# A change to a kernel

A Trainium2 kernel in raw Bass. Each change is traced through the code before it is run; then its result is given, and at the end why.

## The inputs

From the reference program:

~~~python
D_MODEL = 1024
BATCH = 1
SEQ = 512
DEPTH = 2
DEC_BATCH = 8
DEC_SEQ = 1
PAST_LEN = 256
PAGE_SIZE = 128
HEAD_DIM = 64
N_HEADS_A = D_MODEL // HEAD_DIM
N_HEADS_B = D_MODEL // HEAD_DIM
N_KV_B = N_HEADS_B // 4
DILATED = ((128, 1), (512, 4), (2048, 16))
N_DIL = len(DILATED)
BLOCK = 128
ROT_DIM = HEAD_DIM // 4
ROPE_THETA = 500000.0
N_GROUPS = 4
EXPERTS_PER_GROUP = 8
N_EXPERTS = N_GROUPS * EXPERTS_PER_GROUP
TOP_K = 2
D_EXPERT = D_MODEL // 4
N_A_LAYERS = DEPTH // 2
N_B_LAYERS = DEPTH - N_A_LAYERS
SB_BIAS_MIN = 2.0
SB_BIAS_MAX = 8.0
RMS_EPS = 1e-6
NEG_INF = -1e30
kernel_name = "yoco_stickbreak_dilated_hmoe_step"
~~~

The reference program's inputs, by name, type and shape:

~~~text
x_prompt: float32 [1, 512, 1024]
x_sample: float32 [8, 1, 1024]
cache_kv_a: float32 [1, 20, 128, 2, 16, 64]
cache_kv_b1: float32 [8, 128, 2, 4, 64]
cache_kv_b2: float32 [8, 256, 2, 4, 64]
cache_kv_b3: float32 [8, 256, 2, 4, 64]
page_table: int32 [8, 2]
g_attn: float32 [2, 1024]
g_ffn: float32 [2, 1024]
w_qkv_a: float32 [1, 1024, 3072]
w_o_a: float32 [1, 1024, 1024]
sb_bias: float32 [1, 16]
g_kv: float32 [1024]
w_kv_b: float32 [1024, 1536]
k_norm_b: float32 [3, 64]
w_q_b: float32 [1, 1024, 3072]
q_norm_b: float32 [1, 3, 64]
w_o_b: float32 [1, 1024, 1024]
w_router_group: float32 [2, 1024, 4]
b_router_group: float32 [2, 4]
w_router_expert: float32 [2, 1024, 32]
b_router_expert: float32 [2, 32]
w_gate: float32 [2, 32, 1024, 256]
w_up: float32 [2, 32, 1024, 256]
w_down: float32 [2, 32, 256, 1024]
~~~

## The kernel

This version passes the check below. Parts that the changes do not touch are left out, as marked.

~~~python
import math
from contextlib import ExitStack, contextmanager
import numpy as np
import concourse.bass as bass
from concourse import mybir
F32 = mybir.dt.float32
I32 = mybir.dt.int32
ALU = mybir.AluOpType
ACT = mybir.ActivationFunctionType
AX_X = mybir.AxisListType.X
ds = bass.ds
D = 1024
SEQ, DEC = 512, 8
# ... lines 14 to 16 left out
NT = len(TILES)
# ... lines 18 to 26 left out
NKV = NH // 4
# ... lines 28 to 59 left out
    half = HD // 8
# ... lines 61 to 120 left out
def build(nc, a, outs):
# ... lines 122 to 127 left out
    x_parked = nc.dram_tensor("x_parked", [DEC, D], F32, kind="Internal").ap()
    sum_rows = nc.dram_tensor("sum_rows", [2, SEQ, 2], F32, kind="Internal").ap()
    q_rows = nc.dram_tensor("q_rows", [NDIL, DEC, NKV, 4 * HD], F32, kind="Internal").ap()
    with ExitStack() as ctx:
        def sb(name, shape, dt=F32, to=ctx, side=None):
            return to.enter_context(nc.sbuf_tensor(name, shape, dt, side=side))
# ... lines 134 to 168 left out
        SQUARED = (NT - 2, NT - 1)
# ... lines 170 to 195 left out
        class Norm:
            count = 0
            def __init__(self, gains):
# ... lines 199 to 201 left out
                self.s_ms, self.s_rstd = (nc.alloc_semaphore(name=f"{n}{self.k}") for n in ("meansq_ready", "rstd_ready"))
# ... lines 203 to 206 left out
            def square(self, act, t, junk):
                rows = TILES[t][1]
                if t:
                    act.wait_ge(self.s_ms, t)
                elif self.k:
                    act.wait_ge(last_norm[0].s_rstd, NT)
                nc.scalar.activation(junk[0:rows, :], x[0:rows, t, :], ACT.Square, scale=D ** -0.5,
                                     accum_out=ss[0:rows, t:t + 1]).then_inc(self.s_ms, 1)
            def power(self, pool, t):
                rows = TILES[t][1]
                pool.wait_ge(self.s_ms, t + 1)
# ... lines 218 to 221 left out
        norm = first_norm = Norm([])
# ... lines 223 to 235 left out
                    pe.wait_ge(self.s_in[turn], 16 * len(pairs))
                if k >= 2:
                    pe.wait_ge(self.s_added, k - 1)
                for m in pairs:
                    last = nc.tensor.matmul(bank(at + n)[0:TILES[t][1], :], oT[:, m, 128 * t:128 * t + TILES[t][1]], self.w[m][:, 512 * n:512 * n + 512],
                                            start=(m == pairs[0]), stop=(m == pairs[-1]))
                last.then_inc(self.s_done, 1)
            def add(self, dve, turn, i, at=6):
                t, n = i // 2, i % 2
                dve.wait_ge(self.s_done, 2 * (NT - 1) * turn + i + 1)
                xh = x[0:TILES[t][1], t, 512 * n:512 * n + 512]
                nc.vector.tensor_tensor(xh, xh, bank(at + n)[0:TILES[t][1], :], ALU.add).then_inc(self.s_added, 1)
            def added(self, t):
                return self.total + 2 if t == NT - 1 else self.total - 2 * (NT - 1) + 2 * t + 2
        PIECE = 2 * D
        SHIFT = 64
        slots = sb("slots", [128, 12 * PIECE + SHIFT])
        apart = sb("apart", [128, 2, PIECE])
        RING = 22
# ... lines 255 to 261 stand in the diff
            return apart[:, i - APART[0]] if i in APART else slots[:, lo:lo + PIECE]
        def last_piece(i):
            return max(range(HOME.index(i), 3 * NE, RING))
        def piece(n):
            p, k = n // 6, n % 6
            return (2 * p + k // 2, k % 2) if k < 4 else (2 * p + k - 4, 2)
        def weight_rows(layer, e, k):
            name, t = (("w_gate", KT), ("w_up", KT), ("w_down", 2))[k]
            return a[name][layer, ds(e, 1)].rearrange("a (p t) f -> p (a t f)", t=t)
        s_gate_up_in = [nc.alloc_semaphore(name=f"gate_up_in{s}") for s in range(SIGNALS)]
        s_down_in = [nc.alloc_semaphore(name=f"down_in{s}") for s in range(SIGNALS)]
        def landed(layer, e, down):
            def counted(upto):
                return sum(32 if HOME[n % RING] in (GAINS, SPLIT) else 16 for n in range(3 * NE)
                           if piece(n)[0] <= upto and piece(n)[0] % SIGNALS == e % SIGNALS and (piece(n)[1] == 2) == down)
            return layer * counted(NE) + counted(e)
        def load_piece(eng, layer, n, dst):
            e, k = piece(n)
            sig = (s_down_in if k == 2 else s_gate_up_in)[e % SIGNALS]
            if len(dst) == 1:
                eng.dma_start(dst[0], weight_rows(layer, e, k)).then_inc(sig, 16)
            else:
                for half, part in enumerate(dst):
                    eng.dma_start(part, weight_rows(layer, e, k)[:, D * half:D * half + D]).then_inc(sig, 16)
        def load_first(eng, layer, homes):
            for i in homes:
                load_piece(eng, layer, HOME.index(i), [home(i)])
# ... lines 289 to 297 left out
        def unit_pieces(g):
            lo, hi = WB + g * KT * UW, WB + (g + 1) * KT * UW
            return [last_piece(i) for i in range(lo // PIECE, -(-hi // PIECE))]
# ... lines 301 to 321 left out
        EARLY_B = (ARENA + KT * TOK) // PIECE
        EARLY_A = DEC * NCH * D // PIECE
        vres = slots[:, 0:EARLY_A * PIECE].rearrange("p (u n) -> p u n", u=DEC * NCH)
# ... lines 325 to 331 left out
        work = slots[:, EARLY_A * PIECE:]
        wq_all = work[:, 0:KT * D].rearrange("p (n k c) -> p n k c", n=NPAIR, k=KT)
        gain_a = sb("gain_a", [128, KT], to=phA)
        last_norm[0] = norm
# ... lines 336 to 353 left out
        with ExitStack() as ph, nc.Block() as block:
# ... lines 355 to 362 left out
            osum, junk = oh_a[:, 0, :], flat(qkvT)[:, 0:D]
            kpast, qb = [vres[:, i, :] for i in range(3)], [vres[:, 3 + i, :] for i in range(QSLOTS)]
            qrow = vres[0:DEC, 5, :]
            prod = gain_row2
            ptf = sb("ptf", [128, 2, DEC * NCH], to=ph)
            zs = sb("zs", [128, NCH, DEC, NH], to=ph)
            spare = wA[:, 0].rearrange("p k n -> p (k n)")
            ws, sps = spare[:, 0:NCH * 128], spare[:, NCH * 128:2 * NCH * 128]
            ws32 = spare[:, 2 * NCH * 128:2 * NCH * 128 + NCH * DEC * 32].rearrange("p (c b h) -> p c b h", c=NCH, b=DEC)
            norm = Norm([a["g_ffn"][0]])
            s_idx = sem("row_index_ready")
# ... lines 374 to 377 left out
            xn, idle, junk0 = vres[:, 12:14, :], vres[:, 14, 0:640], vres[:, 15, :]
# ... lines 379 to 409 left out
            def _(sp):
# ... lines 411 to 465 left out
                norm.load(sp)
# ... lines 467 to 472 left out
                load_first(sp, 0, range(NHOME))
                load_first(sp, 0, APART)
# ... lines 475 to 477 left out
            def _(pe):
                def turn_in(t):
# ... lines 480 to 483 left out
                    for k in range(KT):
                        last = nc.tensor.transpose(turned_bank(t)[:, k, 0:rows], xn[0:rows, t % 2, k:D:KT], ident[0:rows, 0:rows])
                    last.then_inc(s_tp, 1)
                def project(m, n, halves=(0, 1)):
# ... lines 488 to 491 left out
                    for h in halves:
# ... lines 493 to 663 left out
            def _(act):
# ... lines 665 to 718 left out
                def square(t):
                    act.wait_ge(out_a.s_added, out_a.added(t))
                    norm.square(act, t, junk)
# ... lines 722 to 730 left out
            def _(dve):
                dve_do.on(dve)
                nc.vector.memset(idle, 0.0).then_inc(s_xn, 1)
                def scaled(t):
# ... lines 735 to 738 left out
                    nc.vector.tensor_scalar(xn[0:rows, t % 2, :], x[0:rows, t, :], rs[0:rows, t:t + 1], None, ALU.mult).then_inc(s_xn, 1)
# ... lines 740 to 760 left out
                nc.vector.tensor_copy(gidx[:, :, :], ptf[:, :, :]).then_inc(s_idx, 1)
# ... lines 762 to 772 left out
                def past_scores(u):
# ... lines 774 to 778 left out
                    nc.vector.tensor_tensor(prod[:, :], kpast[u % 3], qb[b % QSLOTS], ALU.mult).then_inc(s_e, 1)
                    dve.wait_ge(s_e, u + 1)
                    nc.vector.reduce_sum(zs[:, c, b, :], prod[:, :].rearrange("p (h e) -> p h e", e=HD), AX_X).then_inc(s_z, 1)
# ... lines 782 to 881 left out
            def _(pool):
# ... lines 883 to 888 left out
                pool.wait_ge(s_idx, 1)
# ... lines 890 to 930 left out
                    if n + 2 < NPAIR:
                        pool.wait_ge(s_a, 2 * n + 2)
                        mix_weights(n + 2)
                    next_keys(units_in(n, 1))
                    if 1 <= n < LAST - 1:
                        for u in (4 + 2 * n, 5 + 2 * n):
                            past(u, 1)
                    if n == LAST - 2:
                        pool.wait_ge(s_e, len(units))
                        for u in range(6):
                            past(u, 1)
                pool.drain()
                for t in range(NT - 2):
                    norm.power(pool, t)
                nc.clear_and_free_semaphores(first_sems + early_sems)
                pool_do.done()
        phA.close()
        ended.append(live.pop())
        def open_ring(sp, sems):
# ... lines 950 to 956 stand in the diff
            over_i = sb("over_i" + L, [1, NOVER + 1], I32, to=phM)
            early = (NHOME, EARLY_B)[layer]
            with ExitStack() as ph, nc.Block() as block:
                oT_flat = flat(oT)
# ... lines 961 to 971 stand in the diff
                over_w = [home(5), home(6), extra[0]]
                over_xT = extra[1][:, 0:D].rearrange("p (k c) -> p k c", k=KT)
                over_row = extra[1][:, D:2 * D]
                taken = [0, 0]
                def table(half, rows, *shape):
                    lo = taken[half]
                    taken[half] = lo + math.prod(shape)
                    assert taken[half] <= PIECE
                    dims = "abcd"[:len(shape)]
                    return scratch[0:rows, half, lo:taken[half]].rearrange(
                        f"p ({' '.join(dims)}) -> p {' '.join(dims)}", **dict(zip(dims, shape)))
                LAST = NE // 2 - 1
                def gate_up_of(w):
                    parts = len(w)
                    return [part.rearrange("p (k f) -> p k f", f=FE)[:, k, :] for part in w for k in range(KT // parts)]
                def down_of(w):
                    return [w[f][:, :] for f in range(2)] if len(w) == 2 else [w[0][:, D * f:D * f + D] for f in range(2)]
                lg = table(0, 128, NT, NG + NE)
                st = sb("st" + L, [128, 9, NT], to=ph)
                g4 = oT_flat[:, KT * SEQ:KT * SEQ + 3 * NT * NG].rearrange("p (i t g) -> p i t g", i=3, t=NT)
                el = table(0, 128, NT, NE)
                oh, picked = sb("oh" + L, [128, 2, NT, NE], to=ph), table(1, 128, NT, NE)
                tmp = table(0, 128, NT, NE)
                rank = sb("rank" + L, [128, NT * NE], to=ph)
                own = table(1, 128, 2, NT * NE)
                place = sb("place" + L, [128, 2 * NT], to=ph)
                at = table(0, 128, 2 * NT, CAP)
                who = table(0, 128, 2 * NT, 2, 2, NE // 2)
                idx = sb("idx" + L, [128, 2, NE // 2], I32, to=ph)
# ... lines 1001 to 1003 left out
                ovb = sb("ovb" + L, [128, NE + 1], to=ph)
                far = table(0, 128, NE)
                ovm = table(1, 1, NOVER, NE)
                ovf = sb("ovf" + L, [1, NOVER + 1], to=ph)
# ... lines 1008 to 1010 left out
                turn_mark = sb("turn_mark" + L, [1, 4], to=ph)
                oidx = sb("oidx" + L, [CAP, 2], I32, to=ph)
                sg = sb("sg" + L, [CAP, 2, FE], to=ph)
                h = sg
                hT = sb("hT" + L, [128, 2, 2, CAP], to=ph)
                PICKS = 13
                at_last, sel, sel_far = [extra[PICKS - NHOME][:, 128 * NT * i:128 * NT * (i + 1)] for i in range(3)]
# ... lines 1018 to 1020 left out
                kept = sb("kept" + L, [128, 2, 2, NT], to=ph)
                share = sb("share" + L, [128, 2, NT, 2], to=ph)
                s_xn, s_tp, s_ev, s_l, s_ex, s_gx, s_oh, s_rk, s_at, s_tab, s_idx, s_nv, s_ob, s_over = (
# ... lines 1024 to 1028 left out
                s_st = {t: lsem(f"xn_stored_from{t}") for t in (0, NT - 2)}
                s_xs = [lsem(f"xs_in{w}") for w in range(2)]
# ... lines 1031 to 1044 left out
                s_parked = lsem("x_samples_parked")
# ... lines 1046 to 1093 left out
                def all_down(eng):
                    all_stored(eng)
                    for q in range(2):
                        eng.wait_ge(s_dn[q], NE // 2)
                @contextmanager
                def further_blocks(eng, prologue=None, count=None, epilogue=None):
                    if count is None:
                        count = over_count(eng)
                    with eng.If(count > 0):
                        if prologue:
                            prologue()
                        with eng.Fori(0, count) as m:
                            yield m, count
                        if eng is nc.vector:
                            eng.wait_ge(o_free, count + 1)
                            nc.vector.memset(sg[:, 0, 0:1], 0.0).then_inc(s_end, 1)
                            eng.wait_ge(s_end, 1)
                        if epilogue:
                            epilogue()
                @block.sync
# ... lines 1114 to 1127 stand in the diff
                        sp.dma_start(xn_rows[128 * t:128 * t + rows, :], xn[t][0:rows, :]).then_inc(s_st[0 if t < NT - 2 else NT - 2], 16)
# ... lines 1129 to 1147 stand in the diff
                    def used(n):
                        e, k = piece(n)
                        if k == 2:
                            sp.wait_ge(s_dn[e % 2], e // 2 + 1)
                        else:
                            sp.wait_ge(s_gu[e % 2], e // 2 + 1)
                    for n in range(RING, PIECES):
                        used(n - RING)
                        load_piece(sp, layer, n, ring[n % RING])
                    if layer == 0:
                        sp.dma_start(gcol[:, :, :], a["unit_gains_b"]).then_inc(s_gcol, 16)
                        for n in unit_pieces(0):
                            used(n)
                        load_unit(sp, 0, 0)
                    used(last_piece(SPLIT))
                    sp.dma_start(x[0:DEC, NT - 1, :], x_parked).then_inc(s_back[layer][NT - 1], 16)
                    for i in range(ARENA // PIECE):
                        used(last_piece(i))
                    all_stored(sp)
                    rows_back(sp, layer, 0)
# ... lines 1168 to 1180 left out
                def _(pe):
# ... lines 1182 to 1229 left out
                    def tables(out, picks, values, width, halves=0):
                        for n, (k, t) in enumerate([(k, t) for k in range(2) for t in range(NT)]):
                            if halves and t == 0:
# ... lines 1233 to 1239 left out
                    tables(bank(7), at, [lambda rows, c, q=q: who[0:rows, c, q].rearrange("p s i -> p (s i)") for q in range(2)],
                           NE, halves=2).then_inc(s_tab, 1)
# ... lines 1242 to 1246 left out
                    pe.wait_ge(s_xs[0], 16)
                    for half in range(2):
                        turn_half(pe, xs, half, s_xt)
                    def experts(v):
# ... lines 1251 to 1257 left out
                        if v < LAST:
                            pe.wait_ge(s_xs[1 - b], 16 * (n + b) + 16)
                            for half in range(2):
                                turn_half(pe, xs if v else ysb, half, s_xt)
# ... lines 1262 to 1286 left out
                    with further_blocks(pe, over_tables) as (m, _):
                        pe.wait_ge(o_in, 48 * m + 48)
                        pe.wait_ge(s_xs[0], 16 * m + 16 * ROUNDS + 16)
                        for k in range(KT):
                            last = nc.tensor.matmul(bank(2)[:, CAP * k:CAP * k + CAP], xs[0:CAP, k:D:KT], ident[0:CAP, 0:CAP],
# ... lines 1292 to 1301 left out
                def _(act):
# ... lines 1303 to 1310 left out
                    if SQUARED[layer] == NT - 2:
                        norm.square(act, NT - 2, xn[NT - 2])
# ... lines 1313 to 1319 left out
                    norm.square(act, NT - 1, xn[NT - 1])
# ... lines 1321 to 1329 left out
                    def experts(v, n, b, last_pair=False, stored=None):
# ... lines 1331 to 1344 left out
                        for q in range(2):
                            act.wait_ge(s_dn[q], v + 1)
                            copy_y_left(y_last if last_pair else ysb, q).then_inc(s_ye[q], 1)
# ... lines 1348 to 1357 left out
                    with further_blocks(act) as (m, _):
# ... lines 1359 to 1365 left out
                        copy_y_left(ysb, 0).then_inc(o_ye, 1)
                @block.vector
                def _(dve):
# ... lines 1369 to 1394 left out
                    dve.wait_ge(norm.s_g, 16)
                    for t, rows in TILES:
                        dve.wait_ge(norm.s_rstd, t + 1)
                        V.scalar_tensor_tensor(out=xn[t][0:rows, :], in0=x[0:rows, t, :], scalar=rs[0:rows, t:t + 1],
                                               in1=norm.gb[0][0:rows, :], op0=ALU.mult, op1=ALU.mult).then_inc(s_xn, 1)
# ... lines 1400 to 1426 left out
                    V.tensor_scalar(idx[:, :, :].rearrange("p s i -> p (s i)"), bank(7)[:, 0:NE], float(NOROW), None, ALU.add).then_inc(s_idx, 1)
# ... lines 1428 to 1497 left out
                    def experts(v, b, stored=None):
# ... lines 1499 to 1506 left out
                        for q in range(2):
                            dve.wait_ge(s_dn[q], v + 1)
                            copy_y_right(y_last if v is LAST else ysb, q).then_inc(s_ye[q], 1)
# ... lines 1510 to 1527 left out
                    with further_blocks(dve, over_places, epilogue=add_far_rows) as (m, _):
# ... lines 1529 to 1534 left out
                        dve.wait_ge(o_dn, m + 2)
                        copy_y_right(ysb, 0).then_inc(o_ye, 1)
                @block.gpsimd
                def _(pool):
                    PAIRS = NE // 2
                    def rows_of(table, n, i):
                        return bass.IndirectOffsetOnAxis(ap=table[:, n, i:i + 1], axis=0)
                    def gather(v):
                        if v >= 2:
                            pool.wait_ge(s_xt, 2 * v if v > 2 else 2)
                        pool.indirect_dma_start(out=(ysb if v == 1 else xs)[:, :], out_offset=None, in_=xn_rows, in_offset=rows_of(idx, 0, v),
                                                bounds_check=TOK - 1, oob_is_err=False).then_inc(s_xs[v % 2], 16)
                    def scatter(v):
                        for q in range(2):
                            pool.wait_ge(s_ye[q], 2 * v + 3)
                        pool.indirect_dma_start(out=y_rows, out_offset=rows_of(idx, 1, v), in_=ysb[:, :], in_offset=None,
                                                bounds_check=2 * TOK - 1, oob_is_err=False).then_inc(s_yo[v % 2], 16)
                    pool_do.on(pool)
                    clear_ended()
                    for t in range(SQUARED[layer], NT):
# ... lines 1555 to 1565 stand in the diff
                    for v in range(PAIRS):
                        if v + 2 < PAIRS:
                            gather(v + 2)
                        elif v == PAIRS - 2:
                            count = over_count(pool)
                        if v < LAST:
                            scatter(v)
                    def over_rows_free():
                        all_down(pool)
                        for t in range(NT):
                            pool.wait_ge(s_back[layer][t], all_back(t))
                    with further_blocks(pool, over_rows_free, count) as (m, _):
                        def mark(n):
                            return nc.gpsimd.tensor_tensor(turn_mark[:, n:n + 1], turn_mark[:, 3:4], turn_mark[:, 3:4], ALU.mult)
                        pool.wait_ge(o_row, m + 1)
                        mark(0).then_inc(s_mark, 1)
                        pool.indirect_dma_start(out=xs[0:CAP, :], out_offset=None, in_=xn_rows,
                                                in_offset=bass.IndirectOffsetOnAxis(ap=oidx[:, 0:1], axis=0),
                                                bounds_check=TOK - 1, oob_is_err=False).then_inc(s_xs[0], 16)
                        pool.wait_ge(s_mark, 2 * m + 3)
                        pool.wait_ge(o_ye, 2 * m + 3)
                        mark(1).then_inc(s_mark, 1)
                        pool.indirect_dma_start(out=y_rows, out_offset=bass.IndirectOffsetOnAxis(ap=oidx[:, 1:2], axis=0),
                                                in_=ysb[0:CAP, :], in_offset=None,
# ... lines 1590 to 1593 left out
            last_norm[0] = norm
            if layer == 0:
                return
            with ExitStack() as ph, nc.Block() as block:
# ... lines 1598 to 1662 left out
                def _(dve):
# ... lines 1664 to 1671 left out
                    def near_summed(t, product):
                        dve.wait_ge(s_back[layer][t], 32)
                        dve.wait_ge(s_sum, product)
                        return V.scalar_tensor_tensor(out=near(t), in0=near(t), scalar=wts[:, 0, t:t + 1], in1=bank(2 * t, 2),
                                                      op0=ALU.mult, op1=ALU.add)
                    def joined(t):
                        dve.wait_ge(s_pool, SHARED.index(t) + 1)
                        return V.tensor_tensor(x[:, t, :], near(t), far(t), ALU.add)
                    weighed(0, 0).then_inc(s_x, 1)
                    dve.wait_ge(s_x, 1)
                    summed(0, 1).then_inc(s_cb, 1)
                    near_summed(1, 2).then_inc(s_x, 1)
                    dve.wait_ge(s_x, 2)
                    joined(1).then_inc(s_cb, 1)
                    near_summed(2, 3).then_inc(s_x, 1)
                    dve.wait_ge(s_x, 3)
                    joined(2).then_inc(s_cb, 1)
                    weighed(END, 0).then_inc(s_x, 1)
                    dve.wait_ge(s_x, 4)
# ... lines 1691 to 1697 stand in the diff
            PARTS = ((0, 1), (2, 3), (4, 5), (6,), (7,))
            def mixed(n):
                return n > 1 and n % NDIL > 0
            chunk0, mixed0 = [0], [0]
            for n in range(NDIL * NKV):
                chunk0.append(chunk0[-1] + (8 if mixed(n) else NT))
                mixed0.append(mixed0[-1] + (4 if mixed(n) else 0))
            arena, xT = slots[:, 0:ARENA], slots[:, ARENA:WB].rearrange("p (k m) -> p k m", k=KT)
            w_flat = wB[:, :, :, :].rearrange("p g k n -> p (g k n)")
            out_b = OutProjection("b", a["w_o_b"][0], [w_flat[:, D * m:D * m + D] for m in range(NPAIR)], (tuple(range(6)), (6, 7)))
            GIVEN = {(1, c): c for c in range(5)} | {(2, c): 5 + c for c in range(3)}
            late = sb("late_b", [128, DEC * 2 * NKV * HD], to=phB)
            past_k, past_v = (buf[:, 0:DEC * 2 * NKV * HD].rearrange("p (b i n) -> p b i n", b=DEC, i=2) for buf in (flat(xT), late))
            n1, n2 = PAST // 4 + 1, PAST // 16 + 1
            ranges = ((1, 0, n1), (2, n1, n1 + n2), (0, n1 + n2, S1ROWS))
            s_past = [sem(f"bs_past_{n}_in") for n in "kv"]
            live.append([])
            with ExitStack() as ph, nc.Block() as block:
                sc = [arena[:, 0:4096].rearrange("p (h b k) -> p h b k", h=4, b=4),
# ... lines 1717 to 1756 left out
                junk = flat(sq)[:, 0:D]
# ... lines 1758 to 1761 left out
                s_cb, s_xt, s_xc, s_gn, s_gain, s_xs, s_wm, s_ws, s_proj, s_ev, s_rope, s_kk = (
# ... lines 1763 to 1779 left out
                def _(sp):
# ... lines 1781 to 1813 left out
                            return src.rearrange("b s c h e -> s b c (h e)")[:, :, c, :]
                        sp.dma_start(dst[:, :, 0, :], rows("cache_kv_b1", 1)).then_inc(s_past[c], 16)
                        sp.dma_start(dst[0:n1 - 1, :, 1, :], rows("cache_kv_b2", 4)).then_inc(s_past[c], 16)
                        sp.dma_start(dst[n1:n1 + n2 - 1, :, 1, :], rows("cache_kv_b3", 16)).then_inc(s_past[c], 16)
                    load_unit(sp, 0, 1)
                    load_unit(sp, 0, 2)
                    sp.dma_start(masks[:, :], a["const"][:, NFIRST:]).then_inc(s_mask, 16)
                    sp.dma_start(gn[:, 0], a["k_norm_b"].partition_broadcast(128)).then_inc(s_gn, 16)
                    sp.dma_start(gn[:, 1], a["q_norm_b"][0].partition_broadcast(128)).then_inc(s_gn, 16)
                    load_router(sp, 1)
                    next_weights(1, 0)
                    next_weights(1, 1)
                    for j in range(NKV):
                        store_kv(j, 0)
                        store_kv(j, 1)
                        near_max(j)
                        if j < NKV - 1:
                            next_weights(j + 1, 2)
                        else:
# ... lines 1833 to 1838 stand in the diff
                        far_max(j)
                        for g in range(2):
                            if j < NKV - 2:
                                next_weights(j + 2, g)
                            elif j == NKV - 2:
                                sp.wait_ge(s_proj, chunk0[3 * (NKV - 1) + g + 1])
                                out_b.load(sp, 0, range(3 * g, 3 * g + 3))
                            far_sums(j, g)
                    for g in range(NDIL):
                        sp.wait_ge(s_kvo[g], 80 * NKV)
                @block.tensor
                def _(pe):
                    def turn_x(t, rows):
                        pe.wait_ge(s_xs, t + 1)
                        dst = bank(TURN_BANK[t], 2).rearrange("p (k m) -> p k m", k=KT)
                        for kt in range(KT):
                            last = nc.tensor.transpose(dst[:, kt, 0:rows], x_rows[t][0:rows, kt:D:KT], ident[0:rows, 0:rows])
                        last.then_inc(s_xt, 1)
                    def project(j, g, c, between=None):
# ... lines 1858 to 2014 left out
                    for j in range(NKV):
                        more = j < NKV - 1
                        def parts(*which):
                            for part in which if more else ():
                                mixed_part(3 * j + 4, part)
                        def ahead(u, c):
                            if u == 0:
                                project(j, 2, c)
                            elif more:
# ... lines 2024 to 2057 left out
                        if more:
# ... lines 2059 to 2063 left out
                        if not more:
# ... lines 2065 to 2096 left out
                def _(act):
# ... lines 2098 to 2110 left out
                    def scale_tokens(t):
                        rows = TILES[t][1]
                        act.wait_ge(s_cb, 3 * t + 3)
                        norm.square(act, t, junk)
                        if t == 0:
                            scale(0, 1, range(KT - 3, KT)).then_inc(s_ws, 1)
                        act.wait_ge(norm.s_rstd, t + 1)
                        nc.scalar.activation(x_rows[t][0:rows, :], x[0:rows, t, :], ACT.Copy, scale=rs[0:rows, t:t + 1]).then_inc(s_xs, 1)
# ... lines 2119 to 2190 left out
                def _(dve):
# ... lines 2192 to 2373 left out
                    for j in range(NKV):
                        more = j < NKV - 1
                        if j == 1:
                            scale_router(dve, 1)
                        def ahead(u, c):
                            if u == 0:
                                evict(j, 2, c)
                            elif more:
# ... lines 2382 to 2385 left out
                        def parts(*which):
                            for part in which if more else ():
# ... lines 2388 to 2396 left out
                        if more:
# ... lines 2398 to 2400 left out
                        if more:
# ... lines 2402 to 2417 left out
                        if more:
# ... lines 2419 to 2431 left out
                        if more:
# ... lines 2433 to 2451 left out
                        if not more:
# ... lines 2453 to 2455 left out
                def _(pool):
# ... lines 2457 to 2459 left out
                    for t in range(NT):
                        norm.power(pool, t)
# ... lines 2462 to 2473 left out
                        shape = [128, NT, 5]
                        pool_do(P.tensor_tensor(ss, ss, C("eps64").unsqueeze(2).to_broadcast(shape), ALU.add))
                        pool_do(P.tensor_tensor(ss, ss, C("mhalf").unsqueeze(2).to_broadcast(shape), ALU.pow))
                        k4 = kq.rearrange("p t (h e) -> p t h e", h=5)
                        pool_do(P.tensor_tensor(k4, k4, s4[:, :, :, 0:1].to_broadcast([128, NT, 5, HD]), ALU.mult))
                        pool_do(P.tensor_tensor(kq, kq, gain[:, g, :].unsqueeze(1).to_broadcast([128, NT, KQ]), ALU.mult))
                        x1, x2 = k4[:, :, :, 0:8], k4[:, :, :, 8:16]
                        cos, sin = (C(m).rearrange("p (t e) -> p t e", e=8).unsqueeze(2).to_broadcast([128, NT, 5, 8])
                                    for m in (("cosr", "sinr") if g else ("cos", "sin")))
                        pool_do(P.tensor_tensor(rp[:, 0], x1, cos, ALU.mult))
                        pool_do(P.tensor_tensor(rp[:, 1], x2, sin, ALU.mult))
                        pool_do(P.tensor_tensor(rp[:, 2], x2, cos, ALU.mult))
                        pool_do(P.tensor_tensor(rp[:, 3], x1, sin, ALU.mult))
                        pool_do(P.tensor_tensor(x1, rp[:, 0], rp[:, 1], ALU.subtract))
                        P.tensor_tensor(x2, rp[:, 2], rp[:, 3], ALU.add).then_inc(s_rope, 1)
                    for j in range(NKV):
                        for g in range(NDIL):
                            front(j, g)
                    pool_do.done()
# ... lines 2493 to 2508 stand in the diff
                s_qin, s_qz, s_qt, s_qm, s_kt, s_kd, s_ka, s_sc, s_mm, s_xx, s_rc = (
                    sem("bs_" + n) for n in ("queries_in", "queries_zeroed", "queries_turned", "queries_ready", "keys_turned",
                                             "keys_copied_dve", "keys_copied_act", "scores_done", "max_ready", "exp_ready", "sums_inverted"))
                s_pt, s_pd, s_pa, s_pv, s_ohc, s_ot, s_fin = (
                    sem("bs_" + n) for n in ("p_turned", "p_copied_dve", "p_copied_act", "pv_done", "heads_copied", "heads_turned", "o_ready"))
                def scores_of(q):
                    return bank(5)[:, SLOTS * q:SLOTS * q + SLOTS]
                def keys_bank(b):
                    return bank(b % 4)[:, 0:2 * SLOTS].rearrange("p (m s) -> p m s", m=2)
                @block.sync
                def _(sp):
                    for c, dst in ((0, past_k), (1, past_v)):
                        for g, lo, hi in ranges:
                            sp.dma_start(dst[hi - 1:hi, :, 1, :], kv_out[g][1][:, :, c].rearrange("b a h e -> a b (h e)")).then_inc(s_own[c], 16)
                        if c == 0:
# ... lines 2524 to 2532 stand in the diff
                def _(pe):
                    def turn_keys(b):
                        if b >= 4:
                            pe.wait_ge(s_ka if b % 2 else s_kd, (b - 4) // 2 + 1)
                        for m in range(2):
                            for tile, rows in ((0, 128), (1, S1ROWS)):
                                last = nc.tensor.transpose(keys_bank(b)[:, m, 128 * tile:128 * tile + rows],
                                                           past_k[0:rows, b, tile, 128 * m:128 * m + 128], ident[0:rows, 0:rows])
                        last.then_inc(s_kt, 1)
                    out_b.product(pe, 1, 0)
                    out_b.product(pe, 1, 1)
                    pe.wait_ge(s_past[0], 48)
                    pe.wait_ge(s_own[0], 48)
                    for b in range(4):
                        turn_keys(b)
                    pe.wait_ge(s_qin, 16)
                    for j in range(NKV):
                        for i in range(4):
                            o = QROWS * (4 * (j // 2) + i)
                            last = nc.tensor.matmul(bank(4)[64 * (j % 2):64 * (j % 2) + 64, o:o + QROWS],
                                                    q_tok[:, 4 * HD * j + HD * i:4 * HD * j + HD * i + HD], ident[0:QROWS, 0:QROWS],
                                                    start=True, stop=True)
                    last.then_inc(s_qt, 1)
# ... lines 2556 to 2611 left out
                def _(dve):
# ... lines 2613 to 2622 left out
                    dve.wait_ge(s_qt, 1)
                    dve.wait_ge(s_qz, 1)
                    turned = bank(4)[:, 0:8 * QROWS].rearrange("p (m i r) -> p m r i", m=2, i=4)
# ... lines 2626 to 2631 left out
                    copy_keys(6)
                    out_b.add(dve, 1, 3)
                    dve.wait_ge(s_sc, 1)
                    both = bank(5)[:, 0:2 * SLOTS].rearrange("p (q s) -> p q s", q=2)
                    dve_do(V.tensor_reduce(sml[:, 0, :], both, AX_X, ALU.max))
                    V.tensor_scalar(sml[:, 1, :], sml[:, 0, :], -SCALE, None, ALU.mult).then_inc(s_mm, 1)
                    out_b.add(dve, 1, 4)
                    out_b.add(dve, 1, 5)
                    dve.wait_ge(s_xx, 2)
                    V.reciprocal(sml[:, 3, :], sml[:, 2, :]).then_inc(s_rc, 1)
                    dve.wait_ge(s_pt, 1)
                    V.tensor_copy(flat(pt[:, 0]), bank(4)[:, 0:256]).then_inc(s_pd, 1)
                    out_b.add(dve, 1, 6)
                    dve.wait_ge(s_rc, 1)
                    for q in range(2):
                        dve.wait_ge(s_pv, q + 1)
                        V.tensor_scalar(oh_b[:, q, :], bank(q)[:, 0:NKV * HD], sml[:, 3, q:q + 1], None, ALU.mult).then_inc(s_ohc, 1)
                    out_b.add(dve, 1, 7)
                    dve.wait_ge(s_ot, 1)
                    for q in range(2):
# ... lines 2652 to 2657 stand in the diff
                        dve.wait_ge(ready, count)
                        xh = x[0:DEC, NT - 1, 512 * n:512 * n + 512]
                        V.tensor_tensor(xh, xh, prod[0:DEC, 512 * n:512 * n + 512], ALU.add).then_inc(out_b.s_added, 1)
                    dve_do.done()
                @block.scalar
                def _(act):
                    def copy_keys(b):
                        act.wait_ge(s_kt, b + 1)
                        nc.scalar.activation(keysT[:, b], keys_bank(b), ACT.Copy).then_inc(s_ka, 1)
                    def square(t):
                        act.wait_ge(out_b.s_added, out_b.added(t))
# ... lines 2669 to 2674 stand in the diff
                        nc.scalar.activation(pr[:, q, :], scores_of(q), ACT.Exp, bias=sml[:, 1, q:q + 1], scale=SCALE,
                                             accum_out=sml[:, 2, q:q + 1]).then_inc(s_xx, 1)
                    square(1)
                    act.wait_ge(s_pt, 1)
                    nc.scalar.activation(flat(pt[0:S1ROWS, 1]), bank(3)[0:S1ROWS, 0:256], ACT.Copy).then_inc(s_pa, 1)
# ... lines 2680 to 2685 stand in the diff
                @block.gpsimd
                def _(pool):
                    pool_do.on(pool)
                    clear_ended()
                    nc.gpsimd.memset(qm[:, :, :, :], 0.0).then_inc(s_qz, 1)
                    for t in range(SQUARED[1]):
                        next_norm.power(pool, t)
# ... lines 2693 to 2710 stand in the diff
_OUTS = [(1, SEQ, D), (DEC, 1, D), (1, 1, SEQ, 2, NH, HD), (1, DEC, 1, 2, NH, HD),
         (1, 128, 2, NKV, HD), (DEC, 1, 2, NKV, HD), (1, SEQ, 2, NKV, HD), (DEC, 1, 2, NKV, HD),
         (1, SEQ, 2, NKV, HD), (DEC, 1, 2, NKV, HD)]
def kernel(**inputs):
    import numpy as _np
    import concourse.bacc as _bacc
    from concourse import mybir as _mybir
    from concourse.bass_utils import run_bass_kernel_spmd as _run
    nc = _bacc.Bacc("TRN2", target_bir_lowering=False, num_devices=1, dynamic_dma_scratch_size=4096)
    arrays, aps = {}, {}
    given = {name: _np.ascontiguousarray(inputs[name]) for name in _INS}
    given["const"] = constants()
    lay_out(given)
    for name, arr in given.items():
        arrays[f"in_{name}"] = arr
        aps[name] = nc.dram_tensor(f"in_{name}", arr.shape, _mybir.dt.from_np(arr.dtype), kind="ExternalInput").ap()
    outs = [nc.dram_tensor(f"out_{i}", shape, _mybir.dt.float32, kind="ExternalOutput").ap() for i, shape in enumerate(_OUTS)]
    build(nc, aps, outs)
    r = _run(nc, [arrays], core_ids=[0])
    return tuple(r.results[0][f"out_{i}"] for i in range(len(_OUTS)))
~~~

## The check

Each version is built for the chip and then run in the instruction-level simulator with its race detector on. The run must end, and the outputs must be finite and agree with the reference within bounds. A version can fail by a data race, a semaphore race, a deadlock, NaN or inf, wrong values, a read of memory that it has not written, or a refusal by the build. The simulator fills memory that was never written with NaN and refuses most reads of bytes that still belong to an earlier tile.

## Change 1, to the kernel above

~~~diff
--- before.py
+++ after.py
@@ -255,7 +255,7 @@
         NHOME = 12
         APART = (18, 19)
         HOME = (5, 6, 18, 19, 9, 10, 11, 12, 0, 1, 2, 3, 4, 7, 8, 13, 14, 20, 15, 21, 16, 17)
-        GAINS, SPLIT = 14, 21
+        GAINS, MORE, SPLIT = 14, 20, 21
         SIGNALS = 8
         def home(i):
             lo = PIECE * i + (SHIFT if i == NHOME - 1 else 0)
@@ -950,7 +950,7 @@
             for s in sems:
                 sp.nop().then_inc(s, 1)
         @scoped
-        def moe(layer, norm, apart_half):
+        def moe(layer, norm, apart_half, more):
             L = str(layer)
             def lsem(n):
                 return sem(f"{n}_{L}")
@@ -961,11 +961,10 @@
                 xsT = [oT_flat[:, D * (2 + w):D * (3 + w)].rearrange("p (k c) -> p k c", k=KT) for w in range(2)]
                 xs, ysb = (sb(n + L, [2 * CAP, D], to=ph) for n in ("xs", "ysb"))
                 spare = sb("spare" + L, [128, 4, D], to=ph)
-                more = sb("more" + L, [128, PIECE], to=ph)
-                xn = [spare[:, w, :] for w in range(NT - 2)] + [ysb, more[:, 0:D]]
+                xn = [spare[:, w, :] for w in range(NT - 2)] + [ysb, xs]
                 scratch = sb("scratch" + L, [128, 2, PIECE], to=ph)
                 extra = [flat(spare[:, 0:2]), flat(spare[:, 2:4]), flat(gain_rows), oT_flat[:, 0:2 * D], scratch[:, 0], scratch[:, 1]]
-                homes = [[w] for w in [home(i) for i in range(NHOME)] + extra + [home(i) for i in APART] + [more[:, :]]]
+                homes = [[w] for w in [home(i) for i in range(NHOME)] + extra + [home(i) for i in APART] + [more]]
                 homes.append([x[:, NT - 1, :], gain_row])
                 homes[GAINS] = [gain_row2, apart_half]
                 ring = [homes[i] for i in HOME]
@@ -1114,14 +1113,13 @@
                 def _(sp):
                     def load_extra(i):
                         load_piece(sp, layer, HOME.index(NHOME + i), homes[NHOME + i])
-                    def load_more():
-                        sp.wait_ge(s_st[NT - 2], 32)
-                        load_piece(sp, layer, HOME.index(20), homes[20])
                     def load_split():
                         sp.wait_ge(s_parked, 16)
                         load_piece(sp, layer, HOME.index(SPLIT), homes[SPLIT])
                     open_ring(sp, s_ye + [o_dn, o_ye, o_free])
                     load_first(sp, layer, range(early, min(early + 2, NHOME)))
+                    if layer == 0:
+                        load_piece(sp, layer, HOME.index(MORE), [more])
                     def store_xn(t):
                         rows = TILES[t][1]
                         sp.wait_ge(s_xn, t + 1)
@@ -1129,19 +1127,25 @@
                     for t in range(NT - 1):
                         store_xn(t)
                     load_first(sp, layer, range(early + 2, NHOME - layer))
+                    def store_samples():
+                        store_xn(NT - 1)
+                        sp.dma_start(x_parked, x[0:DEC, NT - 1, :]).then_inc(s_parked, 16)
+                    if layer == 1:
+                        store_samples()
                     sp.wait_ge(s_st[0], 16 * (NT - 2))
                     load_extra(0)
                     load_extra(1)
-                    store_xn(NT - 1)
-                    sp.dma_start(x_parked, x[0:DEC, NT - 1, :]).then_inc(s_parked, 16)
                     if layer == 0:
+                        store_samples()
                         sp.wait_ge(s_cleared, 16 * (-(-2 * TOK // 128)))
                         load_extra(GAINS - NHOME)
-                    load_more()
                     sp.wait_ge(s_l, NT)
                     load_extra(3)
                     load_split()
-                    sp.wait_ge(s_xs[0], 16)
+                    if layer == 0:
+                        sp.wait_ge(s_xs[0], 16)
+                    else:
+                        sp.wait_ge(s_idx, 1)
                     load_extra(4)
                     sp.wait_ge(s_over, 1)
                     load_extra(5)
@@ -1555,11 +1559,11 @@
                         norm.power(pool, t)
                     pool_do.done()
                     nc.gpsimd.memset(turn_mark[:, 3:4], 0.0).then_inc(s_mark, 1)
+                    pool.wait_ge(s_st[NT - 2], 32)
                     nc.gpsimd.memset(xs[:, :], 0.0).then_inc(s_mark, 1)
                     pool.wait_ge(s_cleared, 16 * (-(-2 * TOK // 128)))
                     pool.wait_ge(s_mark, 2)
                     pool.wait_ge(s_st[0], 16 * (NT - 2))
-                    pool.wait_ge(s_st[NT - 2], 32)
                     pool.wait_ge(s_idx, 1)
                     gather(0)
                     gather(1)
@@ -1691,7 +1695,7 @@
                     for cols in HALVES:
                         summed(END, 5, cols).then_inc(s_cb, 1)
         @scoped
-        def layer_b(norm, next_norm, half):
+        def layer_b(norm, next_norm, spare_places):
             STEPS, STEP0 = (4, 2, 2), (0, 4, 6)
             NSTEP, NPART = sum(STEPS), 8
             UQ, UH, HK = UW // 4, UW // 2, KT // 2
@@ -1833,6 +1837,7 @@
                             sp.wait_ge(s_proj, chunk0[-1])
                             out_b.load(sp, 1, (6, 7))
                             load_past(0, past_k)
+                            load_first(sp, 1, APART)
                         store_kv(j, 2)
                         if j == NKV - 1:
                             load_past(1, past_v)
@@ -2493,16 +2498,15 @@
             last_norm[0] = norm
             ended.append(live.pop())
             SLOTS, QROWS = 128 + S1ROWS, NDIL * DEC
-            apart_half = half(1)
+            apart_half, more = spare_places(1)
             with ExitStack() as ph, nc.Block() as block:
-                q_tok = sb("q_tok", [QROWS, D], to=ph)
+                shared = sb("shared_rows", [128, D], to=ph)
+                q_tok, prod, junk = shared[0:QROWS], shared[0:DEC], shared
                 qm = sb("q_masked", [128, 2, QROWS, 32], to=ph)
                 keysT = sb("past_kT", [128, DEC, 2, SLOTS], to=ph)
                 pr = sb("pr", [128, 2, SLOTS], to=ph)
                 pt = sb("ptb", [128, 2, 2, 128], to=ph)
                 oh_b = sb("oh_b", [128, 2, NKV * HD], to=ph)
-                prod = sb("prodb", [DEC, D], to=ph)
-                junk = sb("junk_s", [128, D], to=ph)
                 sml = sb("sml", [128, 4, 2], to=ph)
                 s_op, s_od, s_oa = (sem("bs_" + n) for n in ("rows_done", "rows_copied_dve", "rows_copied_act"))
                 s_own = [sem(f"bs_own_{n}_in") for n in "kv"]
@@ -2524,9 +2528,9 @@
                             sp.dma_start(q_tok[:, :], q_rows.rearrange("g b j n -> (g b) (j n)")).then_inc(s_qin, 16)
                     next_norm.load(sp)
                     load_first(sp, 1, range(ARENA // PIECE))
-                    load_first(sp, 1, APART)
                     load_first(sp, 1, (NHOME - 1,))
                     load_piece(sp, 1, HOME.index(GAINS), [gain_row2, apart_half])
+                    load_piece(sp, 1, HOME.index(MORE), [more])
                     sp.wait_ge(s_kt, DEC)
                     load_first(sp, 1, range(ARENA // PIECE, EARLY_B))
                 @block.tensor
@@ -2652,6 +2656,7 @@
                         V.tensor_copy(oT[:, :, SEQ + 4 * q:SEQ + 4 * q + 4].rearrange("p (j m) i -> p j m i", m=2),
                                       bank(4)[:, 32 * q:32 * q + 32].rearrange("p (j i m) -> p j m i", j=NKV, i=4)).then_inc(s_fin, 1)
                     dve.wait_ge(s_op, 1)
+                    dve.wait_ge(next_norm.s_ms, SQUARED[1])
                     for q in range(2):
                         V.tensor_copy(prod[0:DEC, 256 * q:256 * q + 256], bank(2)[32 * q:32 * q + DEC, 0:256]).then_inc(s_od, 1)
                     for n, ready, count in ((0, s_od, 2), (1, s_oa, 2)):
@@ -2669,6 +2674,7 @@
                         next_norm.square(act, t, junk)
                     for b in (1, 3, 5, 7):
                         copy_keys(b)
+                    act.wait_ge(s_qt, 1)
                     square(0)
                     act.wait_ge(s_mm, 1)
                     for q in range(2):
@@ -2680,6 +2686,7 @@
                     square(2)
                     square(3)
                     act.wait_ge(s_op, 1)
+                    act.wait_ge(next_norm.s_ms, SQUARED[1])
                     for q in range(2, 4):
                         nc.scalar.activation(prod[0:DEC, 256 * q:256 * q + 256], bank(2)[32 * q:32 * q + DEC, 0:256], ACT.Copy).then_inc(s_oa, 1)
                     copy_ahead(act, 1)
@@ -2693,18 +2700,19 @@
                     pool_do.done()
         s_out = sem("y_stored")
         norm_b, norm_ffn1 = Norm([]), Norm([a["g_ffn"][1]])
-        def half_piece(layer, to):
-            return sb(f"apart_half{layer}", [128, D], to=to, side="right")[:, :]
+        def spare_places(layer, to):
+            apart_half = sb(f"apart_half{layer}", [128, D], to=to, side="right")
+            return apart_half[:, :], sb(f"more{layer}", [128, PIECE], to=to, side="right")[:, :]
         with ExitStack() as phM:
-            moe(0, norm, half_piece(0, phM))
+            moe(0, norm, *spare_places(0, phM))
         router_of_layer(1)
         rows_of_layer(1)
         with ExitStack() as phH:
-            halves = {}
+            places = {}
             with ExitStack() as phB:
-                layer_b(norm_b, norm_ffn1, lambda layer: halves.setdefault(layer, half_piece(layer, phH)))
+                layer_b(norm_b, norm_ffn1, lambda layer: places.setdefault(layer, spare_places(layer, phH)))
             with ExitStack() as phM:
-                moe(1, norm_ffn1, halves[1])
+                moe(1, norm_ffn1, *places[1])
 _INS = ["x_prompt", "x_sample", "cache_kv_a", "cache_kv_b1", "cache_kv_b2", "cache_kv_b3", "page_table", "g_attn", "g_ffn",
         "w_qkv_a", "w_o_a", "sb_bias", "g_kv", "w_kv_b", "k_norm_b", "w_q_b", "q_norm_b", "w_o_b", "w_router_group",
         "b_router_group", "w_router_expert", "b_router_expert", "w_gate", "w_up", "w_down"]
~~~

### Trace

1. Hunks in order.
 - `MORE = 20` gets a name.
 - `moe` takes `more`; its own 8 KiB `more` buffer goes; the sample tile of `xn` moves from `more[:, 0:D]` to `xs`.
 - `load_more` goes, with its wait `s_st[NT - 2] >= 32`; layer 0 loads MORE ahead of the `xn` stores.
 - `store_samples` moves ahead of the `s_st[0]` wait in layer 1; `load_extra(4)` waits on `s_idx` there.
 - Pool waits `s_st[NT - 2]` before the memset of `xs`.
 - Layer B loads APART in its first block.
 - `q_tok`, `prod` and `junk` share `shared_rows`.
 - Layer 1's MORE loads in layer B's last block.
 - Waits on `s_ms` and `s_qt` are added; `spare_places` returns two right-side buffers.

2. Ring bookkeeping. `HOME.index(20)` is 17, and `piece(17)` has p=2, k=5, so expert 5's down weight, on `s_down_in[5]`. It adds 16, as `counted` expects, since 20 is not in (GAINS, SPLIT). The index of `more` in `homes` is 12 + 6 + 2 = 20. MORE is issued once per layer: in `moe` under `layer == 0`, and in layer B for layer 1. The deleted `load_more` was the only other issue. The count balances.

3. Does the early MORE write hit live data? `more` is now its own buffer, no longer `xn[4]`, so nothing in `moe` touches it before expert 5. In layer 0 it is allocated before the block opens, and in layer 1 before layer B's last block opens. No printed line in either block uses those bytes otherwise, so the removed wait is not needed for them.

4. What else leaned on `s_st[NT - 2] >= 32` in SP? After it came `load_extra(3)` behind `s_l`, and `load_split` behind `s_parked`. The split writes `x[:, NT - 1, :]` and `gain_row`. `s_parked` follows `store_xn(NT - 1)`, which waits `s_xn >= 5`, after the last read of the gain row by VectorE; the DMA to `x_parked` has then landed too. The split stays ordered.

5. `xs` as sample tile. ScalarE squares tile 4 into `xs`; VectorE, after `s_rstd >= 5`, writes `xn[4]`; SP stores it. Stores of tiles 3 and 4 raise `s_st[NT - 2]` to 32. Pool then runs `memset(xs)`, raising `s_mark` to 2, waits for it, and gathers. At 32 both DMAs are complete, since only the full sum of two 16s can reach it. `ysb` (tile 3) gets gather 1 after the same wait. The write-after-read is closed.

6. Can the later memset deadlock? Pool's `norm.power` calls come before it, so `s_rstd` reaches 5 without it. Tiles 0 to 4 are then scaled. In layer 0 SP passes `s_st[0] >= 48`, stores the samples, and only then waits `s_cleared`. In layer 1 the store comes earlier still. No printed waiter of `s_mark` precedes the stores. Who issues the clears in layer 0 is left out. No cycle shows.

7. Layer 1, `load_extra(4)` writes `scratch[:, 0]`, home of `lg`, `at`, `who` and `far`. Formerly `s_xs[0] >= 16` was required. That came from gather 0, which Pool issued after `s_idx >= 1`. Pool's other waits there concern `xs`, stores and clearing, not `scratch`. VectorE raises `s_idx` when it has read bank 7, the product of `at` and `who`, after PE's `s_tab`. So the new wait orders the PE reads of those tables just as the longer chain did. The later use of `far` lies in left-out lines, but `s_xs[0]` gave it no order beyond `s_idx` either.

8. `shared`: 128 rows of 4 KiB. The DMA fills rows 0 to 23; PE reads them and raises `s_qt`. Could `square(0)` overwrite `q_tok` early? The new `act.wait_ge(s_qt, 1)` precedes it. Could that hang? ScalarE first does `copy_keys(1,3,5,7)`; PE raises `s_qt` right after keys 0 to 3 and the `s_qin` wait, independent of any square. It does not hang.

9. `prod`: VectorE and ScalarE write rows 0 to 7 after `s_op`, and both now wait `next_norm.s_ms >= 4`. `SQUARED[1]` is NT - 1 = 4, and squares 0 to 3 each raise `s_ms` by one, so all `junk` writes are complete. The two engines write columns 0 to 511 and 512 to 1023, apart. Through `s_qt` and the squares, PE's `q_tok` reads are ordered too. Is there a cycle? `square(3)` needs `out_b.added(3)`, reached by `out_b.add(dve, 1, 7)`, which is before VectorE's new wait. ScalarE's squares 2 and 3 precede its own `s_op` wait. The chain ends.

10. APART moved into layer B's first block, behind `s_proj >= chunk0[-1]` and the `load_past` call. Does anything in that block use `apart`? The printed views go to `arena`, `xT`, `w_flat` and `late`; lines 1717 to 1756 are left out. No printed line shows a use after all projections. The pieces are n = 2 and 3, expert 1's gate and up, on `s_gate_up_in[1]`, whose layer-0 increments were all consumed in `moe(0)`. Nothing printed conflicts.

11. Space and names. Layer B's last block drops 8 KiB (three 4 KiB buffers become one) and gains 8 KiB of `more`; `moe` trades 8 KiB for 8 KiB. The right-side buffers are entered half first, then `more`, and leave in reverse. Inner `more = j < NKV - 1` lines are local to engine functions, so SP's `[more]` in the last block sees the buffer. Slices of `shared` serve as matmul operand, DMA target and activation output, all starting at partition 0. All are legal.

12. Weighing. No printed line leads to a failure. The riskiest new access is `junk` and `prod` over `q_tok`, closed by `act.wait_ge(s_qt, 1)` and the two waits on `next_norm.s_ms`. The open remainder is a hidden user of `apart` in layer B's first block that is not ordered before the APART loads, which would make a data race. The forecast is a pass.

Verdict before the run: it passes the check (chance of passing: 75 in 100).

### Result

The version passed the check. It also gave the right result on a Trainium2 chip.

## Why change 1 passed

A near version failed with a data race:

~~~text
RaceCondition: Single-core race (core 0)
WRITE(shared_rows) without proper synchronization with prior op WRITE(shared_rows) which is Activation instruction #706, but this WRITE is only synchronized with Activation instructions through #705.
Prior Instruction I-9584 : ACT Activation wait:S[meansq_ready3]>=3 out=[dt.float32@shared_rows_set:[[1024, 128], [1, 1024]], dt.float32@ss_set+3:[[5, 128], [1, 1]]] in=[dt.float32@x_set+3072:[[5120, 128], [1, 1024]], 0, 0.03125, 0] func=ActivationFunctionType.Square  update:S[meansq_ready3]++1
[cut]
~~~

From that version to this one:

~~~diff
--- before.py
+++ after.py
@@ -2687,4 +2687,5 @@
                     square(3)
                     act.wait_ge(s_op, 1)
+                    act.wait_ge(next_norm.s_ms, SQUARED[1])
                     for q in range(2, 4):
                         nc.scalar.activation(prod[0:DEC, 256 * q:256 * q + 256], bank(2)[32 * q:32 * q + DEC, 0:256], ACT.Copy).then_inc(s_oa, 1)
~~~

The riskiest place is `shared`, where `q_tok`, `prod` and `junk` now lie on the same rows. `act.wait_ge(s_qt, 1)` holds `square(0)` until PE has read `q_tok`. Before `prod` is written, VectorE and ScalarE each run a wait on `next_norm.s_ms` for `SQUARED[1]`, which is 4; the squares of tiles 0 to 3 raise it once each on completion.

The near version lacked only ScalarE's copy of that wait. Its message names two writes of `shared_rows`: the prior one is a Square with `ss_set+3` that waits for `meansq_ready3` at 3, which is `square(3)`. Because `square(3)` itself waits for 3, the engine has seen the first three squares complete, matching "only synchronized with Activation instructions through #705"; the fourth is #706. The message as cut here does not name the unsynchronised WRITE's instruction, but it is the `prod` activation in `range(2, 4)`: VectorE's copies into `prod` already had their wait, and the one added line, which ended the race, stands before that activation.

The deciding rule comes from the message: a place in the same ScalarE queue does not order two writes, and `s_op` carries no news of `square(3)`. The Trainium skill calls ScalarE's queue strict FIFO and measures stale same-engine reads; whether this write pair would go wrong on the chip without the wait was not run. The full version gave the right result on a chip.

The trace in hindsight. Step 9 decided it: both engines wait for `s_ms` at 4, the four squares each add one, so every `junk` write is complete before `prod`, and the wait cannot close a cycle because `out_b.add(dve, 1, 7)` precedes it. Step 8 closes the `q_tok` side. Step 10 rested on left-out lines about users of `apart`, and step 6 on an unprinted issuer of the clears. The passing run settles both for the simulator: no race on `apart` and no deadlock was reported.

To carry over. When a scratch output and a later result are merged into one buffer, check that every engine writing the result is ordered after the completion of the last scratch write (here by a wait on its count), the engine that made the scratch write included.
